# A change to a kernel

A Trainium2 kernel in Tile. Each change is traced through the code before it is run; then its result is given, and at the end why.

## The inputs

From the reference program:

~~~python
D_MODEL = 1024
BATCH = 1
SEQ = 256
DEPTH = 2
HEAD_DIM = 64
MIX_WIDTH = D_MODEL
A_HEADS = 4
DIFF_QK_DIM = HEAD_DIM // 2
DIFF_V_DIM = HEAD_DIM
B_HEADS = 6
C_HEADS = 6
DILATED_PATTERNS = ((128, 1), (512, 4), (2048, 16))
Q_BLOCK = 128
ROPE_THETA = 10000.0
D_FF = 2816
CONV_WIDTH = 3
NORM_EPS = 1e-6
SUBLN_EPS = 1e-5
FORGET_BIAS_INIT = 4.0
A_Q = A_HEADS * 2 * DIFF_QK_DIM
A_K = A_HEADS * 2 * DIFF_QK_DIM
A_V = A_HEADS * DIFF_V_DIM
B_W = B_HEADS * HEAD_DIM
C_W = C_HEADS * HEAD_DIM
IN_COLS = A_Q + A_K + A_V + 3 * B_W + 3 * C_W + C_HEADS
GRID_W = 64
EPS = 1e-6
NA_HEADS = 6
NA_WIN_H = 8
NA_WIN_W = 16
A_WIDTH = NA_HEADS * HEAD_DIM
MLA_HEADS = 6
MLA_Q_RANK = 256
MLA_KV_RANK = 128
MLA_NOPE = 64
MLA_ROPE = 32
MLA_QK = MLA_NOPE + MLA_ROPE
MLA_V = 64
B_WIDTH = MLA_HEADS * MLA_V
CONV_GROUPS = 4
CONV_CH = CONV_GROUPS * HEAD_DIM
CONV_W = 3
C_WIDTH = CONV_CH
D_MIX = A_WIDTH + B_WIDTH + C_WIDTH
IN_COLS_2 = sum(IN_SIZES)
N_EXPERTS = 16
EXPERT_FF = 1024
def setup_inputs(seed=0):
    out = dict(first_inputs(seed))
    for name, value in second_inputs(seed + 1).items():
        if name != "x":
            out[name + "_2"] = value
    return out
def setup_inputs(seed=0):
    import zlib
    import numpy as np
    out = dict(_drawn_inputs(seed))
    spreads = {}
    factors = {'g_attn': 3.952,
     'diff_lambda': 3.565,
     'subln_g': 5.825,
     'g_mlp': 3.276,
     'conv_b': 4.23,
     'q_norm_a_2': 3.117,
     'k_norm_a_2': 3.32,
     'cq_norm_2': 3.652,
     'q_norm_b_2': 3.806,
     'k_norm_b_2': 3.653,
     'b_router_2': 8.0}
    for name, (base, spread) in spreads.items():
        noise = np.random.default_rng([zlib.crc32(name.encode()), seed]).standard_normal(out[name].shape)
        drawn = base * np.exp(spread * noise) if base else spread * noise
        out[name] = jnp.asarray(drawn.astype(out[name].dtype))
    for name, factor in factors.items():
        out[name] = (out[name] * factor).astype(out[name].dtype)
    return out
~~~

## The kernel

This version passes the check below. Parts that the changes do not touch are left out, as marked.

~~~python
import math
from contextlib import ExitStack
import numpy as np
import concourse.bass as bass
import concourse.tile as tile
from concourse import mybir
from concourse._compat import with_exitstack
F32 = mybir.dt.float32
F32R = mybir.dt.float32r
AF = mybir.ActivationFunctionType
ALU = mybir.AluOpType
AX = mybir.AxisListType
D = 1024
T = 256
# ... lines 15 to 17 left out
NE = 16
NEG = -1.0e30
# ... lines 20 to 26 stand in the diff
        self.slot, self.shape, self.dt, self.ops = slot, tuple(shape), dt, ops
    def _with(self, shape, name, *args, **kw):
        return View(self.slot, shape, args[0] if name == "bitcast" else self.dt, self.ops + ((name, args, kw),))
    def __getitem__(self, idx):
        return self._with(np.broadcast_to(np.int8(0), self.shape)[idx].shape, "__getitem__", idx)
    def bitcast(self, dt):
        return self._with(self.shape, "bitcast", dt)
    def to_broadcast(self, shape):
        return self._with(shape, "to_broadcast", list(shape))
    def rearrange(self, pattern, **sizes):
        def parse(side):
            out, group = [], None
            for w in side.replace("(", " ( ").replace(")", " ) ").split():
                if w == "(":
                    group = []
                elif w == ")":
                    out.append(group)
                    group = None
                elif group is None:
                    out.append([w])
                else:
                    group.append(w)
            return out
        left, right = (parse(p) for p in pattern.split("->"))
        size = dict(sizes)
        for names, n in zip(left, self.shape):
            known = math.prod(size[w] for w in names if w in size)
            for w in names:
                if w not in size:
                    size[w] = n // known
        return self._with([math.prod(size[w] for w in g) for g in right], "rearrange", pattern, **sizes)
    def get(self):
        ap = self.slot.get()
        for name, args, kw in self.ops:
            ap = getattr(ap, name)(*args, **kw)
        return ap
class Slot:
# ... lines 64 to 70 stand in the diff
        return self.ap
class Part(Slot):
# ... lines 73 to 78 stand in the diff
class Engine:
    def __init__(self, program, key, real):
        self.program, self.key, self.real = program, key, real
    def __getattr__(self, name):
        call = getattr(self.real, name)
# ... lines 84 to 91 stand in the diff
        self.ops, self.bufs = [], {}
        self.exp_ops, self.silu_ops, self.load = [], [], None
    def tile(self, pool, shape, dt, name, tag, bufs):
        self.bufs[tag] = bufs
        slot = Slot(lambda: pool.tile(list(shape), dt, name=name, tag=tag, bufs=bufs), tag)
        return View(slot, shape, dt)
# ... lines 98 to 162 left out
        elif func in (AF.Exp, AF.Ln):
# ... lines 164 to 166 left out
        op.deps, op.slots = deps, []
# ... lines 168 to 179 left out
    def order(self):
        import bisect
        ops = self.ops
# ... lines 183 to 187 left out
        free = {tag: [0.0] * n for tag, n in self.bufs.items()}
        engines = {e: [] for e in self.LAG}
        clock = {e: 0.0 for e in self.LAG}
        for o in ops:
            if o.left == 0:
                engines[o.engine].append(o.index)
# ... lines 194 to 202 stand in the diff
        while len(out) < len(ops):
            while ops[oldest].start is not None:
                oldest += 1
            best = None
            for e, ready in engines.items():
                found, tried = None, 0
                for i in ready:
# ... lines 210 to 215 left out
                    for s in o.slots:
                        if not s.live:
                            need[s.tag] = need.get(s.tag, 0) + 1
# ... lines 219 to 226 stand in the diff
                    if not ok:
                        continue
# ... lines 229 to 254 left out
            clock[e] = end
            for s in o.slots:
# ... lines 257 to 268 stand in the diff
                if u.left == 0:
                    bisect.insort(engines[u.engine], u.index)
            out.append(o)
# ... lines 272 to 280 left out
def ring_plan():
    plan = []
    for l in range(DEPTH):
# ... lines 284 to 287 left out
        if l + 1 < DEPTH:
            plan += [("mod", l + 1, 0, i) for i in range(2)]
        plan += [("wout", l)]
        for h in range(2):
# ... lines 292 to 310 stand in the diff
def rows(w):
    k, m = w.shape
    return w.reshape(k // 128, 128, m).transpose(1, 0, 2).reshape(128, -1)
def pick(w, cols):
    padded = np.concatenate([w, np.zeros((w.shape[0], 1), w.dtype)], axis=1)
    return padded[:, cols]
def chunk_data(tag, I):
    kind, l = tag[0], tag[1]
# ... lines 319 to 337 left out
    if kind == "down":
        h, i = tag[2], tag[3]
        return blocks(I["w_down"][l][h * 1408:(h + 1) * 1408, i * 512:(i + 1) * 512])
# ... lines 341 to 354 stand in the diff
    return rows(I[{"eg": "w_gate_2", "eu": "w_up_2", "ed": "w_down_2"}[kind]][l, e])
def cols8(v):
# ... lines 357 to 359 left out
def vec1(I, l):
    return np.concatenate([
        cols8(I["g_attn"][l]), cols8(I["g_mlp"][l]),
        *[cols8(I["conv_w"][l, i]) for i in range(3)], cols8(I["conv_b"][l]),
        np.tile(I["subln_g"][l], 2)[:, None], rep(I["forget_bias"][l]),
# ... lines 365 to 377 stand in the diff
    [0, 8, 1, 1, 2, 1, 1, 1, 6, 8, 8, 16, 128]).tolist()
def na_bias(rpb):
# ... lines 380 to 384 left out
    off = kc[None] - c[:, None] + 15
# ... lines 386 to 388 left out
        idx = np.where(inside[:, None, :], ro[None, :, None] * 31 + off[:, None, :], 465)
        out.append(pad[:, idx].transpose(1, 0, 2, 3))
    return np.concatenate(out, axis=0).reshape(128, -1)
# ... lines 392 to 405 left out
    src = p // dim * dim + (p % dim + dim // 2) % dim
# ... lines 407 to 409 left out
def const_main():
    k = np.arange(128)
    tri = (k[:, None] <= k[None]).astype(np.float32)
# ... lines 413 to 422 stand in the diff
    off = diag + 128
    d = np.concatenate([off, diag], axis=1)
# ... lines 425 to 429 left out
    cb, sb = rope_tab(64)
    return np.concatenate([ca, sa, cb, sb, causal, lnc, swap_perm(64)], axis=1)
# ... lines 432 to 447 stand in the diff
        "cv": np.concatenate([cols8(I["c"][0]), cols8(I["g_final"])] + [cols8(I["b_mod"][l]) for l in range(2)], axis=1),
        "dl": np.concatenate([rep(I["diff_lambda"][l]) for l in range(2)], axis=1),
# ... lines 450 to 455 left out
def hybrid_kernel(ctx: ExitStack, tc: tile.TileContext, A, out, taps=None):
    nc = tc.nc
    prog = Program()
    V, S, PE, DMA = (Engine(prog, k, e) for k, e in
                     (("V", nc.vector), ("S", nc.scalar), ("PE", nc.tensor), ("D", nc.sync)))
    ringp = ctx.enter_context(tc.tile_pool(name="ringp", bufs=RING))
    res = ctx.enter_context(tc.tile_pool(name="res", bufs=1))
    wk = ctx.enter_context(tc.tile_pool(name="wk", bufs=6))
    sm = ctx.enter_context(tc.tile_pool(name="sm", bufs=8))
    ps = ctx.enter_context(tc.tile_pool(name="ps", bufs=2, space=bass.MemoryType.PSUM))
    uid = [0]
    def nm(s):
# ... lines 468 to 474 stand in the diff
        return prog.tile(sm, [128, 8], F32, nm("ti"), "ti", 12)[:, :n]
    def one_of(pool, shape, name, dt=F32):
        return prog.tile(pool, shape, dt, nm(name), name, 1)
    def psum(tag, bufs):
        return lambda: prog.tile(ps, [128, 512], F32, nm(tag), tag, bufs)
    acc, tps, sps, ops = psum("acc", 2), psum("tps", 2), psum("sps", 3), psum("ops", 1)
# ... lines 481 to 507 stand in the diff
                DMA.dma_start(taps[name][k], t)
    xT = one_of(res, [128, 8, T], "x")
    x8 = [View(Part(xT, (slice(None), k)), [128, T], F32) for k in range(8)]
# ... lines 511 to 517 stand in the diff
    DMA.dma_start(xT, A["x"].rearrange("p (k t) -> p k t", t=T), writes=x8)
    DMA.dma_start(cm, A["cm"])
    DMA.dma_start(pv, A["pv"])
# ... lines 521 to 534 stand in the diff
        hi = prog.tile(wk, [128, 512], F32R, nm("whi"), "whi", 3)
        lo = prog.tile(wk, [128, 512], F32R, nm("wlo"), "wlo", 3)
# ... lines 537 to 539 left out
    def proj(po, w, nk, xh, xl, m=128):
# ... lines 541 to 550 left out
    def proj_v(w, base, kstride, width, xh, xl, pv):
        per = 512 // width if width <= 256 else 1
        for k0 in range(0, 8, per):
            src = w[:, base + k0 * kstride:base + k0 * kstride + per * width]
            hi, lo = split(src, per * width)
            for k in range(k0, k0 + per):
                s = slice((k - k0) * width, (k - k0 + 1) * width)
                for b in range(2):
                    t = slice(b * 128, (b + 1) * 128)
# ... lines 560 to 566 stand in the diff
            if k % 2:
                V.tensor_mul(sq, t, t)
# ... lines 569 to 589 stand in the diff
    def norm_split(tiles, g, shift):
        pb = rms_bcast(tiles, D)
        xh, xl = hl_pair()
# ... lines 593 to 605 stand in the diff
        S.preload_act_table_set("natural_log_exp_and_others")
    V.memset(sct, 0.0)
# ... lines 608 to 623 left out
        po = acc()
# ... lines 625 to 631 left out
        row = [kb(), kb()]
# ... lines 633 to 644 left out
    def rope(src, cos, sin, perm, scale, n=slice(0, 128)):
        t1, t2 = kb(), kb()
        V.scalar_tensor_tensor(t1, src, scale, cos, op0=ALU.mult, op1=ALU.mult)
        V.scalar_tensor_tensor(t2, src, scale, sin, op0=ALU.mult, op1=ALU.mult)
# ... lines 649 to 656 left out
    def causal_scores(q, k, mask, fneg=None, ftok=None, heads=None):
        sp = [sps(), sps()]
        for b in (1, 0):
            n = 128 * (b + 1)
            o = 128 * b
            for i in range(2):
                PE.matmul(sp[i][:, o:o + n], q[i][:, b * 128:(b + 1) * 128], k[i][:, :n],
# ... lines 664 to 670 stand in the diff
        mx, nb, s4, r4 = tiny(4), tiny(4), tiny(4), tiny(4)
        for b in (1, 0):
            for i in range(2):
# ... lines 674 to 687 left out
    def attend(maps, vs, po, off=0):
        parts = []
# ... lines 690 to 698 left out
        for i, (o, t0, t1) in enumerate(parts):
            PE.matmul(po[o, :], vs(0, i), t0, start=True, stop=False)
        for i, (o, t0, t1) in enumerate(parts):
            PE.matmul(po[o, 128:256], vs(1, i), t1[:, :128], start=False, stop=True)
# ... lines 703 to 715 stand in the diff
        S.square(s[:parts], src)
        return s
    def first_layer(l):
        P = p1[l]
        M = mods[l]
        xh, xl = norm_split(x8, gain(l, P_GATT, M[0][:, 8:16]), M[0][:, 0:8])
# ... lines 722 to 744 left out
        def vhead(h):
            return lambda b, i: vt[b][(h + i) // 4][:, ((h + i) % 4) * 64:((h + i) % 4) * 64 + 64]
# ... lines 747 to 750 left out
        for c in range(2):
# ... lines 752 to 763 left out
            o = kb()
            S.copy(o, po)
# ... lines 766 to 772 stand in the diff
        v_half(1, w, 0)
        qk += [qk_block(w, 4 + j, 4 + j) for j in range(4)]
# ... lines 775 to 786 left out
        for c in range(3):
            po = full_pair(4, c, 4 + 2 * c, cf[:, C_LNC:C_LNC + 256])
            o = kb()
            S.copy(o, po)
# ... lines 791 to 807 stand in the diff
        V.scalar_tensor_tensor(az, z, -1.0, z, op0=ALU.mult, op1=ALU.min)
# ... lines 809 to 820 stand in the diff
        PE.matmul(fq[:, 6:12], tri, lf[:, 6:12], start=False, stop=True)
        ftok = one_of(sm, [128, 12], "ftok")
# ... lines 823 to 839 left out
        xh, xl = norm_split(x8, gain(l, P_GMLP, M[2][:, 0:8]), M[1][:, 8:16])
# ... lines 841 to 870 left out
        tap(f"mlp{l}", x8)
# ... lines 872 to 882 stand in the diff
                PE.matmul(sp[i][:, b * 256:(b + 1) * 256], q[i][:, b * 128:(b + 1) * 128], k[i],
                          start=True, stop=True)
        nb, s4, r4 = tiny(4), tiny(4), tiny(4)
        P4 = [kb() for _ in range(4)]
        if bias is None:
# ... lines 888 to 896 stand in the diff
                i, b = divmod(n, 2)
                V.tensor_tensor_reduce(P4[n], sp[i][:, b * 256:b * 256 + 256], bias(i, b), 1.0, FMIN,
# ... lines 899 to 902 left out
        po = ops()[:, :256]
# ... lines 904 to 922 left out
    def group_norm(os, n0, n, mh, ml, Q):
        pb = rms_bcast(os, n)
        for c, o in enumerate(os):
            V.scalar_tensor_tensor(o, o, Q[:, Q_ON + n0 + c:Q_ON + n0 + c + 1], pb, op0=ALU.mult, op1=ALU.mult)
# ... lines 927 to 1068 stand in the diff
            S.activation(aff[:, b], aff[:, b], AF.Exp, bias=nmx[:, b:b + 1], accum_out=s2[:, b:b + 1])
# ... lines 1070 to 1099 left out
        hh, hl = hl_pair()
        for b in range(2):
            for g in range(2):
                p = tps()
                for j in range(4):
# ... lines 1105 to 1132 stand in the diff
                    for j in range(4):
# ... lines 1134 to 1188 left out
~~~

## The check

Each version is built for the chip and then run in the instruction-level simulator with its race detector on. The run must end, and the outputs must be finite and agree with the reference within bounds. A version can fail by a data race, a semaphore race, a deadlock, NaN or inf, wrong values, a read of memory that it has not written, or a refusal by the build. The simulator fills memory that was never written with NaN and refuses most reads of bytes that still belong to an earlier tile. Tile gives a tile its slot at its first write; tiles of one tag take their slots in the order in which the code first writes them, while other ready work may be reordered; a deadlock over slots is found when the kernel is built.

## Change 1, to the kernel above

~~~diff
--- before.py
+++ after.py
@@ -20,7 +20,7 @@
 FMIN = -3.0e38
 EPS = 1e-6
 SUBLN_EPS = 1e-5
-RING = 4
+RING = 8
 PSUM_TAGS = ("acc", "tps", "sps", "ops")
 class View:
     def __init__(self, slot, shape, dt, ops=()):
@@ -64,7 +64,7 @@
     def __init__(self, make, tag):
         self.make, self.tag, self.ap = make, tag, None
         self.writers, self.readers, self.users, self.end = {}, [], 0, 0.0
-        self.live = self.queued = False
+        self.live, self.first, self.last = False, None, None
     def get(self):
         if self.ap is None:
             self.ap = self.make()
@@ -73,6 +73,14 @@
     def __init__(self, whole, index):
         super().__init__(lambda: whole.get()[index], None)
         self.live = True
+class Chunk:
+    def __init__(self, cols, tiles):
+        self.cols, self.tiles = cols, tiles
+    def __getitem__(self, idx):
+        a, b = idx[1].start, idx[1].stop
+        i = max(i for i in range(len(self.tiles)) if self.cols[i] <= a)
+        assert b <= self.cols[i + 1]
+        return self.tiles[i][idx[0], a - self.cols[i]:b - self.cols[i]]
 class Op:
     def __init__(self, **kw):
         self.__dict__.update(kw)
@@ -84,8 +92,7 @@
         return lambda *args, **kw: self.program.record(self.key, call, name, args, kw)
 class Program:
     LAG = {"PE": 230.0, "V": 120.0, "S": 130.0, "D": 2000.0}
-    WINDOW, NEAR, FAR = 4000, 200, 900
-    RESERVE = {"kb": 8}
+    WINDOW = 4000
     IN_ORDER = ("acc", "whi", "wlo", "ring")
     TICK, BUSY = 3413.0, 3060.0
     def __init__(self):
@@ -194,9 +201,14 @@
         queues = {tag: [] for tag in self.IN_ORDER}
         for o in ops:
             for s in o.slots:
-                if s.tag in queues and not s.queued:
-                    s.queued = True
-                    queues[s.tag].append(s)
+                if s.first is None:
+                    s.first = o.index
+                    if s.tag in queues:
+                        queues[s.tag].append(s)
+                s.last = o.index
+        held = {tag: np.zeros(len(ops) + 1, int) for tag in self.bufs}
+        for s in {s for o in ops for s in o.slots if s.tag is not None}:
+            held[s.tag][s.first:s.last + 1] += 1
         heads = dict.fromkeys(queues, 0)
         hot, columns, tick = False, 0.0, 0.0
         oldest, out = 0, []
@@ -219,8 +231,7 @@
                             if s.tag in queues and queues[s.tag][heads[s.tag]] is not s:
                                 ok = False
                     for tag, n in need.items():
-                        keep = self.RESERVE.get(tag, 0) if i > oldest + self.NEAR else 0
-                        if len(free[tag]) < n + keep or (keep and i > oldest + self.FAR):
+                        if len(free[tag]) < n or (i > oldest and held[tag][oldest:i].max() + n > self.bufs[tag]):
                             ok = False
                             break
                         t = max(t, free[tag][n - 1])
@@ -257,12 +268,14 @@
                 if not s.live:
                     s.live = True
                     free[s.tag].pop(0)
+                    held[s.tag][oldest:s.first] += 1
                     if s.tag in queues:
                         heads[s.tag] += 1
                 s.users -= 1
                 s.end = max(s.end, end + o.lag)
                 if s.users == 0 and s.tag is not None:
                     bisect.insort(free[s.tag], s.end)
+                    held[s.tag][oldest:s.last + 1] -= 1
             for u in o.users:
                 u.ready = max(u.ready, end + o.lag if u.deps[o] else t)
                 u.left -= 1
@@ -292,19 +305,20 @@
             plan += [("up", l, h, i) for i in range(3)]
             plan += [("down", l, h, i) for i in range(2)]
     for l in range(DEPTH_2):
-        plan += [("s", l, 0), ("s", l, 1), ("s", l, 2), ("wout2", l)]
+        plan += [("s", l, i) for i in range(5)] + [("wout2", l)]
         for e in range(NE):
             plan += [("eg", l, e), ("eu", l, e), ("ed", l, e)]
     return plan
-def chunk_cols(tag):
+S_COLS = (4096,), (4096,), (3584,), (3840,), (4096, 2048)
+def pieces(tag):
     kind = tag[0]
-    if kind == "up":
-        return (8, 8, 6)[tag[3]] * 1024
+    if kind == "up" and tag[3] == 2:
+        return 4096, 2048
     if kind == "down":
-        return 4 * 1408
+        return 2816, 2816
     if kind == "s":
-        return (8192, 5 * 1024 + 1920, 6 * 1024)[tag[2]]
-    return 8192
+        return S_COLS[tag[2]]
+    return 4096, 4096
 def blocks(w):
     k, m = w.shape
     return w.reshape(k // 128, 128, m // 128, 128).transpose(1, 2, 0, 3).reshape(128, -1)
@@ -341,14 +355,18 @@
     if kind == "s":
         w = I["w_in_2"][l]
         if tag[2] == 0:
-            return blocks(np.concatenate([w[:, 0:768], w[:, 1152:1408]], axis=1))
+            kr = pick(w, [-1] * 64 + list(range(1536, 1568)) + list(range(1552, 1568)) + list(range(1536, 1552)))
+            return blocks(np.concatenate([w[:, 1152:1536], kr], axis=1))
+        if tag[2] == 1:
+            return blocks(np.concatenate([w[:, 384:768], w[:, 0:128]], axis=1))
         if tag[2] == 2:
-            return blocks(w[:, 1568:2336])
-        uq = I["w_uq_2"][l].reshape(2, 128, 6, 96).transpose(1, 2, 0, 3).reshape(128, -1)
-        kv = I["w_ukv_2"][l].reshape(128, 6, 128)
-        kr = pick(w, [-1] * 64 + list(range(1536, 1568)) + [-1] * 32)
-        return np.concatenate([rows(w[:, 768:1152]), blocks(w[:, 1408:1536]), blocks(kr), uq,
-                               kv[:, :, :64].reshape(128, -1), kv[:, :, 64:].reshape(128, -1)], axis=1)
+            uq = I["w_uq_2"][l].reshape(2, 128, 6, 96)[..., list(range(96)) + list(range(80, 96)) + list(range(64, 80))]
+            return np.concatenate([blocks(w[:, 128:384]), uq.transpose(1, 2, 0, 3).reshape(128, -1)], axis=1)
+        if tag[2] == 3:
+            kv = I["w_ukv_2"][l].reshape(128, 6, 128)
+            return np.concatenate([rows(w[:, 768:1152]), kv[:, :, :64].reshape(128, -1),
+                                   kv[:, :, 64:].reshape(128, -1)], axis=1)
+        return blocks(np.concatenate([w[:, 1568:1824], w[:, 2080:2336], w[:, 1824:2080]], axis=1))
     if kind == "wout2":
         return blocks(I["w_out_2"][l])
     e = tag[2]
@@ -365,13 +383,13 @@
         rows(I["w_in"][l][:, 3072:3078])], axis=1)
 P_GATT, P_GMLP, P_CW, P_CB, P_SUB, P_FB, P_FZ, P1 = np.cumsum(
     [0, 8, 8, 66, 22, 1, 6, 48]).tolist()
-def pad128(v):
-    return np.concatenate([v, np.zeros(128 - v.size, v.dtype)])[:, None]
+def swap16(v):
+    return np.concatenate([v, v[80:96], v[64:80]])[:, None]
 def vec2(I, l):
     return np.concatenate([
         cols8(I["norm_mix_2"][l]), np.tile(I["q_norm_a_2"][l], 2)[:, None],
         np.tile(I["k_norm_a_2"][l], 2)[:, None], cols8(I["cq_norm_2"][l]), cols8(I["ckv_norm_2"][l]),
-        pad128(I["q_norm_b_2"][l]), pad128(I["k_norm_b_2"][l]),
+        swap16(I["q_norm_b_2"][l]), swap16(I["k_norm_b_2"][l]),
         *[cols8(I["conv_w_2"][l, i]) for i in range(3)], cols8(I["out_norm_2"][l]),
         cols8(I["norm_ffn_2"][l]), rep(I["b_router_2"][l]), rows(I["w_router_2"][l])], axis=1)
 Q_NM, Q_QA, Q_KA, Q_CQ, Q_CKV, Q_QB, Q_KB, Q_CW, Q_ON, Q_NF, Q_BR, Q_WR, P2 = np.cumsum(
@@ -413,10 +431,11 @@
     blk = (k[:, None] // 64 == k[None] // 64).astype(np.float32)
     return np.concatenate([
         np.eye(128, dtype=np.float32), tri, swap_perm(32), blk,
+        np.tile(np.eye(32, dtype=np.float32), (4, 2)),
         rep(np.arange(1, 33, dtype=np.float32)),
         rep(np.array([EPS, 1.0, 1e-6 * 64, 1e-6 * 96] +
                      [SUBLN_EPS / (1.0 - lam_init(l)) ** 2 for l in range(2)], np.float32))], axis=1)
-M_ID, M_TRI, M_PA, M_BLK, M_IOTA, M_EPS, MC = np.cumsum([0, 128, 128, 128, 128, 32, 6]).tolist()
+M_ID, M_TRI, M_PA, M_BLK, M_FOLD, M_IOTA, M_EPS, MC = np.cumsum([0, 128, 128, 128, 128, 64, 32, 6]).tolist()
 def const_first():
     i = np.arange(128)
     diag = i[:, None] - i[None]
@@ -432,16 +451,18 @@
 C_CA, C_SA, C_CB, C_SB, C_CAU, C_LNC, C_PB, CF = np.cumsum([0, 256, 256, 256, 256, 256, 256, 128]).tolist()
 def const_second():
     c, s = rope_tab(32, True)
-    return np.concatenate([c, s], axis=1)
+    return np.concatenate([np.ones((64, T), np.float32), c[:32], -s[:32]], axis=0)
 def pack(I):
     plan = ring_plan()
-    n = sum(128 * chunk_cols(t) for t in plan)
+    n = sum(128 * sum(pieces(t)) for t in plan)
     ring = np.empty(n, np.float32)
     at = 0
     for t in plan:
-        c = chunk_cols(t) * 128
-        ring[at:at + c].reshape(128, -1)[...] = chunk_data(t, I)
-        at += c
+        data, col = chunk_data(t, I), 0
+        for c in pieces(t):
+            ring[at:at + 128 * c].reshape(128, c)[...] = data[:, col:col + c]
+            at += 128 * c
+            col += c
     x = I["x"][0].T.reshape(8, 128, T).transpose(1, 0, 2).reshape(128, -1)
     out = {
         "ring": ring, "x": x,
@@ -468,7 +489,7 @@
         uid[0] += 1
         return f"{s}_{uid[0]}"
     def kb(dt=F32):
-        return prog.tile(res, [128, 256], dt, nm("kb"), "kb", 29)
+        return prog.tile(res, [128, 256], dt, nm("kb"), "kb", 26)
     def tiny(n):
         if n > 8:
             return prog.tile(sm, [128, 16], F32, nm("tz"), "tz", 3)[:, :n]
@@ -481,27 +502,26 @@
     plan = ring_plan()
     state = {"at": 0, "off": 0}
     ahead = []
-    def prefetch(parts=1):
+    def prefetch():
         tag = plan[state["at"]]
-        ahead.append((tag, fetch(*tag, parts=parts)))
+        ahead.append((tag, fetch(*tag)))
     def chunk(*tag):
         if not ahead:
             prefetch()
         got, t = ahead.pop(0)
         assert got == tag, (got, tag)
         return t
-    def fetch(*tag, parts=1):
-        assert plan[state["at"]] == tag, (plan[state["at"]], tag)
-        n = chunk_cols(tag)
-        o = state["off"]
+    def fetch(*tag):
         state["at"] += 1
-        state["off"] += 128 * n
-        t = prog.tile(ringp, [128, 8192], F32, nm("ring"), "ring", RING)
-        src = A["ring"][o:o + 128 * n].rearrange("(p f) -> p f", p=128)
-        for i in range(parts):
-            c = slice(i * n // parts, (i + 1) * n // parts)
-            DMA.dma_start(t[:, c], src[:, c])
-        return t
+        cols, tiles = [0], []
+        for n in pieces(tag):
+            o = state["off"]
+            state["off"] += 128 * n
+            t = prog.tile(ringp, [128, 4096], F32, nm("ring"), "ring", RING)
+            DMA.dma_start(t[:, :n], A["ring"][o:o + 128 * n].rearrange("(p f) -> p f", p=128))
+            cols.append(cols[-1] + n)
+            tiles.append(t)
+        return Chunk(cols, tiles)
     def tap(name, tiles):
         if taps and name in taps:
             for k, t in enumerate(tiles):
@@ -511,7 +531,7 @@
     cv = one_of(res, [128, 16 + 48 * 2], "cv")
     cm = one_of(res, [128, MC], "cm")
     pv = one_of(res, [128, 2 * (P1 + P2)], "pv")
-    cf = one_of(res, [128, CF], "cst")
+    cf = one_of(res, [128, 2304], "cst")[:, :CF]
     dl = kb()
     DMA.dma_start(cv, A["cv"])
     prefetch()
@@ -521,14 +541,22 @@
     DMA.dma_start(dl, A["dl"])
     prefetch()
     DMA.dma_start(cf, A["cf"])
-    prefetch(parts=2)
+    prefetch()
     ident = cm[:, M_ID:M_ID + 128]
     tri = cm[:, M_TRI:M_TRI + 128]
     one = cm[:, M_EPS + 1:M_EPS + 2]
     ones = one.to_broadcast([128, 128])
     permA = cm[:, M_PA:M_PA + 128]
     blk64 = cm[:, M_BLK:M_BLK + 128]
+    fold = cm[64:128, M_FOLD:M_FOLD + 64]
     iota = cm[:, M_IOTA:M_IOTA + 32]
+    pair6 = one_of(res, [128, 6], "pair6")
+    pick6 = one_of(res, [128, 6], "pick6", F32R)[:38]
+    V.tensor_add(pair6, ident[:, 0:6], ident[:, 6:12])
+    V.tensor_add(pick6, ident[:38, 0:6], ident[:38, 32:38])
+    part = one_of(res, [128, 3], "part", F32R)[:64]
+    for i, n in enumerate((1, 4, 2)):
+        V.tensor_scalar(part[:, i:i + 1], one[:64], n / 32.0, None, op0=ALU.mult)
     def epsc(i, n=128):
         return cm[:n, M_EPS + i:M_EPS + i + 1]
     def split(src, n):
@@ -560,7 +588,7 @@
                     PE.matmul(pv[b], xh[k][:, t], lo[:, s], start=(k == 0), stop=False)
                     PE.matmul(pv[b], xl[k][:, t], hi[:, s], start=False, stop=False)
                     PE.matmul(pv[b], xh[k][:, t], hi[:, s], start=False, stop=(k == 7))
-    def rms_bcast(tiles, n):
+    def sum_squares(tiles, n, rhs=None):
         p = tps()
         for k, t in enumerate(tiles):
             sq = kb()
@@ -569,21 +597,32 @@
             else:
                 S.square(sq, t)
             for b in range(2):
-                PE.matmul(p[:, b:b + 1], sq[:, b * 128:(b + 1) * 128], one,
+                PE.matmul(p[:, b * n:(b + 1) * n], sq[:, b * 128:(b + 1) * 128], one if rhs is None else rhs[:, k],
                           start=(k == 0 and b == 0), stop=(k == len(tiles) - 1), skip_group_check=True)
-        r = tiny(2)
-        S.activation(r, p[:, 0:2], AF.Ln, scale=1.0 / n, bias=epsc(0))
-        u, t = tiny(2), tiny(2)
-        V.tensor_scalar(u, p[:, 0:2], -0.5 / n, -0.5 * EPS, op0=ALU.mult, op1=ALU.add)
+        return p
+    def rsqrt(v, scale, eps):
+        r, u, t = tiny(2), tiny(2), tiny(2)
+        if eps is None:
+            S.activation(r, v, AF.Ln, scale=scale)
+            V.tensor_scalar(u, v, -0.5 * scale, None, op0=ALU.mult)
+        else:
+            S.activation(r, v, AF.Ln, scale=scale, bias=epsc(0))
+            V.tensor_scalar(u, v, -0.5 * scale, -0.5 * eps, op0=ALU.mult, op1=ALU.add)
         S.activation(r, r, AF.Exp, scale=-0.5)
         V.tensor_mul(t, u, r)
         V.tensor_mul(t, t, r)
         V.scalar_tensor_tensor(r, t, 1.5, r, op0=ALU.add, op1=ALU.mult)
-        pb = tps()
+        return r
+    def token_rows(r, m=128):
+        p = tps()
         for b in range(2):
-            PE.matmul(pb[:, b * 128:(b + 1) * 128], r[:, b:b + 1].to_broadcast([128, 128]), ident,
+            PE.matmul(p[:m, b * 128:(b + 1) * 128], r[:, b:b + 1].to_broadcast([128, m]), ident,
                       start=True, stop=True)
-        return pb[:, :256]
+        return p[:m, :256]
+    def rms_token(tiles, n):
+        return rsqrt(sum_squares(tiles, 1)[:, 0:2], 1.0 / n, EPS)
+    def rms_bcast(tiles, n):
+        return token_rows(rms_token(tiles, n))
     def hl_pair():
         t = [prog.tile(res, [128, T], F32R, nm("h"), "h", 16) for _ in range(16)]
         return t[:8], t[8:]
@@ -593,13 +632,9 @@
         for k in range(8):
             t = kb()
             V.scalar_tensor_tensor(t, tiles[k], g[:, k:k + 1], pb, op0=ALU.mult, op1=ALU.mult)
-            if shift is None:
-                S.copy(xh[k], t)
-                V.tensor_sub(xl[k], t, xh[k].bitcast(F32))
-            else:
-                S.activation(xh[k], t, AF.Identity, bias=shift[:, k:k + 1])
-                V.scalar_tensor_tensor(xl[k], t, shift[:, k:k + 1], xh[k].bitcast(F32),
-                                       op0=ALU.add, op1=ALU.subtract)
+            S.activation(xh[k], t, AF.Identity, bias=shift[:, k:k + 1])
+            V.scalar_tensor_tensor(xl[k], t, shift[:, k:k + 1], xh[k].bitcast(F32),
+                                   op0=ALU.add, op1=ALU.subtract)
         return xh, xl
     sct = one_of(res, [128, 8, 32], "sct")
     def log_exp_set():
@@ -664,7 +699,7 @@
                           start=True, stop=fneg is None)
             if fneg is not None:
                 for i in range(2):
-                    PE.matmul(sp[i][:, o:o + n], ident[0:6, heads + i:heads + i + 1].to_broadcast([6, 128]),
+                    PE.matmul(sp[i][:, o:o + n], pick6[:, heads + i:heads + i + 1].to_broadcast([38, 128]),
                               fneg[:, :n], start=False, stop=True)
         pa, pb_, pc = kb(), kb(), kb()
         dst = [(pc[:, 0:128], 0), (pc[:, 128:256], 1), (pa, 2), (pb_, 3)]
@@ -703,13 +738,18 @@
     def split_f32(dst_h, dst_l, src):
         S.copy(dst_h, src)
         V.tensor_sub(dst_l, src, dst_h.bitcast(F32))
-    def rstd_part(sq, mat, epsi, scale_n, parts=128):
-        p = tps()
+    def rstd_part(sq, mat, scale_n, epsi=None, extra=None):
+        p = tps()[:, :256]
         for j, s in enumerate(sq):
-            PE.matmul(p[:parts, :256], mat[:parts, :parts] if mat is not None else one[:parts].to_broadcast([parts, parts]), s[:parts], start=(j == 0), stop=(j == len(sq) - 1))
+            PE.matmul(p, ones if mat is None else mat, s, start=(j == 0), stop=(extra is None and j == len(sq) - 1))
+        if extra is not None:
+            PE.matmul(p, *extra, start=False, stop=True)
         r = kb()
-        S.activation(r[:parts], p[:parts, :256], AF.Ln, scale=scale_n, bias=epsc(epsi, parts))
-        S.activation(r[:parts], r[:parts], AF.Exp, scale=-0.5)
+        if epsi is None:
+            S.activation(r, p, AF.Ln, scale=scale_n)
+        else:
+            S.activation(r, p, AF.Ln, scale=scale_n, bias=epsc(epsi))
+        S.activation(r, r, AF.Exp, scale=-0.5)
         return r
     def square(src, parts=128):
         s = kb()
@@ -766,7 +806,7 @@
             sq = kb()
             V.tensor_mul(sq, o, o)
             g2 = 1.0 - lam_init(l)
-            r = rstd_part([sq], blk64, 4 + l, 1.0 / 64 / g2 ** 2)
+            r = rstd_part([sq], blk64, 1.0 / 64 / g2 ** 2, 4 + l)
             V.scalar_tensor_tensor(o, o, P[:, P_SUB:P_SUB + 1], r, op0=ALU.mult, op1=ALU.mult)
             otf.append(o)
         w = chunk("p", l, 1)
@@ -791,17 +831,19 @@
             otf.append(o)
         qk += [qk_block(w, j, 8 + j) for j in range(2, 8)]
         zps = tps()
-        wf = kb(F32R)[:, :96].rearrange("p (a k) -> p a k", a=2)
-        S.copy(wf[:, 0], P[:, P_FZ:P_FZ + 48])
-        V.tensor_sub(wf[:, 1], P[:, P_FZ:P_FZ + 48], wf[:, 0].bitcast(F32))
-        n = 0
+        wf = kb(F32R)[:, :96].rearrange("p (k a h) -> p k a h", k=8, a=2)
+        wz = P[:, P_FZ:P_FZ + 48].rearrange("p (k h) -> p k h", k=8)
+        S.copy(wf[:, :, 0], wz)
+        V.tensor_sub(wf[:, :, 1], wz, wf[:, :, 0].bitcast(F32))
         for k in range(8):
-            for a, b_ in ((xh, 1), (xl, 0), (xh, 0)):
-                for b in range(2):
-                    PE.matmul(zps[:, b * 6:b * 6 + 6], a[k][:, b * 128:(b + 1) * 128],
-                              wf[:, b_, k * 6:k * 6 + 6], start=(n == 0), stop=(n >= 46),
-                              skip_group_check=True)
-                    n += 1
+            wk12 = wf[:, k].rearrange("p a h -> p (a h)")
+            PE.matmul(zps[:12, :256], wk12, xh[k], start=(k == 0), stop=False, skip_group_check=True)
+            PE.matmul(zps[:6, :256], wk12[:, 0:6], xl[k], start=False, stop=(k == 7), skip_group_check=True)
+        zt = kb()
+        S.copy(zt[:12], zps[:12, :256])
+        zps = tps()
+        for b in range(2):
+            PE.matmul(zps[:, b * 6:b * 6 + 6], zt[:12, b * 128:(b + 1) * 128], pair6[:12], start=True, stop=True)
         z, az, lf = tiny(12), tiny(12), tiny(12)
         V.tensor_add(z.rearrange("p (b h) -> p b h", b=2), zps[:, 0:12].rearrange("p (b h) -> p b h", b=2),
                      P[:, None, P_FB:P_FB + 6].to_broadcast([128, 2, 6]))
@@ -809,12 +851,18 @@
         S.activation(az, az, AF.Exp)
         S.activation(az, az, AF.Ln, bias=1.0)
         V.scalar_tensor_tensor(lf, z, 0.0, az, op0=ALU.min, op1=ALU.subtract)
+        lw = kb()[:, :76].rearrange("p (b h) -> p b h", b=2)
+        V.memset(lw, 0.0)
+        for o in (0, 32):
+            V.tensor_copy(lw[:, :, o:o + 6], lf.rearrange("p (b h) -> p b h", b=2))
         fp = tps()
-        PE.matmul(fp[:6, 0:128], lf[:, 0:6], tri, start=True, stop=True)
-        PE.matmul(fp[:6, 128:256], lf[:, 0:6], ones, start=True, stop=False)
-        PE.matmul(fp[:6, 128:256], lf[:, 6:12], tri, start=False, stop=True)
-        fneg = kb()[:6]
-        S.activation(fneg, fp[:6, 0:256], AF.Copy, scale=-1.0)
+        PE.matmul(fp[:38, 0:128], lw[:, 0], tri, start=True, stop=True)
+        PE.matmul(fp[:38, 128:256], lw[:, 0], ones, start=True, stop=False)
+        PE.matmul(fp[:38, 128:256], lw[:, 1], tri, start=False, stop=True)
+        fneg = kb(F32R)[:38]
+        S.activation(fneg, fp[:38, :256], AF.Copy, scale=-1.0)
+        V.scalar_tensor_tensor(fneg[32:38], fp[32:38, :256], -1.0, fneg[32:38].bitcast(F32),
+                               op0=ALU.mult, op1=ALU.subtract)
         fq = tps()
         PE.matmul(fq[:, 0:6], tri, lf[:, 0:6], start=True, stop=True)
         PE.matmul(fq[:, 6:12], ones, lf[:, 0:6], start=True, stop=False)
@@ -872,11 +920,7 @@
     mod_round(0, 0)
     for l in range(DEPTH):
         first_layer(l)
-    pb = rms_bcast(x8, D)
-    for k in range(8):
-        V.scalar_tensor_tensor(x8[k], x8[k], cv[:, 8 + k:9 + k], pb, op0=ALU.mult, op1=ALU.mult)
-    tap("first", x8)
-    def soft_pair(q, k, v, bias):
+    def soft_pair(q, k, v, bias, rq=None):
         sp = [sps(), sps()]
         for b in range(2):
             for i in range(2):
@@ -888,9 +932,10 @@
             for i in range(2):
                 V.tensor_reduce(nb[:, 2 * i:2 * i + 2], sp[i].rearrange("p (b k) -> p b k", b=2), AX.X, ALU.max,
                                 negate=True)
+            V.tensor_mul(nb, nb, rq)
             for n in range(4):
                 S.activation(P4[n], sp[n // 2][:, (n % 2) * 256:(n % 2) * 256 + 256], AF.Exp,
-                             bias=nb[:, n:n + 1], accum_out=s4[:, n:n + 1])
+                             bias=nb[:, n:n + 1], scale=rq[:, n:n + 1], accum_out=s4[:, n:n + 1])
         else:
             mx = tiny(4)
             for n in range(4):
@@ -927,142 +972,186 @@
             split_f32(mh[n0 + c], ml[n0 + c], o)
     def second_layer(l):
         Q = p2[l]
-        nbt = one_of(res, [128, 4, 384], "cst")
-        DMA.dma_start(nbt, A["nb"][l][:, :1536].rearrange("p (h k) -> p h k", h=4))
-        nb = [[nbt[:, h, 128:384], nbt[:, h, 0:256]] for h in range(4)]
-        for h in range(4, 6):
-            nb.append([kb(), kb()])
-            for b in range(2):
-                o = h * 384 + 128 - 128 * b
-                DMA.dma_start(nb[h][b], A["nb"][l][:, o:o + 256])
-        xh, xl = norm_split(x8, Q[:, Q_NM:Q_NM + 8], None)
-        w = chunk("s", l, 0)
-        def block(j):
+        nbt = one_of(res, [128, 6, 384], "cst")
+        DMA.dma_start(nbt, A["nb"][l].rearrange("p (h k) -> p h k", h=6))
+        nb = [[nbt[:, h, 128:384], nbt[:, h, 0:256]] for h in range(6)]
+        xh, xl = hl_pair()
+        if l == 0:
+            gf = cv[:, 8:16]
+            g, two = tiny(8), one_of(sm, [128, 8, 2], "two")
+            V.tensor_mul(g, gf, Q[:, Q_NM:Q_NM + 8])
+            V.tensor_copy(two[:, :, 0], one.to_broadcast([128, 8]))
+            V.tensor_mul(two[:, :, 1], gf, gf)
+        else:
+            g = Q[:, Q_NM:Q_NM + 8]
+        for k in range(8):
+            S.activation(xh[k], x8[k], AF.Copy, scale=g[:, k:k + 1])
+            V.scalar_tensor_tensor(xl[k], x8[k], g[:, k:k + 1], xh[k].bitcast(F32), op0=ALU.mult, op1=ALU.subtract)
+        ms = tiny(2)
+        if l == 0:
+            p = sum_squares(x8, 2, two)
+            V.tensor_scalar(ms, p[:, 0:4:2], EPS / D, EPS * EPS, op0=ALU.mult, op1=ALU.add)
+            V.scalar_tensor_tensor(ms, p[:, 1:4:2], 1.0 / D, ms, op0=ALU.mult, op1=ALU.add)
+            rfin = rsqrt(p[:, 0:4:2], 1.0 / D, EPS)
+        else:
+            p = sum_squares(x8, 1)
+            V.tensor_scalar(ms, p[:, 0:2], 1.0 / D, EPS, op0=ALU.mult, op1=ALU.add)
+        rt = rsqrt(ms, 1.0, None)
+        pm = token_rows(ms, 64)
+        em = kb(F32R)[:64]
+        S.activation(em, pm, AF.Copy, scale=64 * EPS)
+        V.scalar_tensor_tensor(em[32:64], pm[32:64], 64 * EPS, em[32:64].bitcast(F32), op0=ALU.mult, op1=ALU.subtract)
+        eps_term = [(part[:, i:i + 1].to_broadcast([64, 128]), em) for i in range(3)]
+        rb, rb2 = kb(), kb()
+        pr = token_rows(rt)
+        S.copy(rb, pr)
+        S.square(rb2, pr)
+        if l == 0:
+            pr = token_rows(rfin)
+            for k in range(8):
+                V.scalar_tensor_tensor(x8[k], x8[k], gf[:, k:k + 1], pr, op0=ALU.mult, op1=ALU.mult)
+            tap("first", x8)
+        def block(w, j):
             po = acc()[:, :256]
             proj(po, w[:, j * 1024:(j + 1) * 1024], 8, xh, xl)
             return po
-        qa, ka = [], []
-        for n in range(6):
-            po = block(n)
-            isq = n < 3
-            r = rstd_part([square(po)], blk64, 2 if isq else 0, 1.0 if isq else 1.0 / 64)
-            t = kb()
-            g = Q_QA if isq else Q_KA
-            V.scalar_tensor_tensor(t, po, Q[:, g:g + 1], r, op0=ALU.mult, op1=ALU.mult)
-            (qa if isq else ka).append(t)
+        w = chunk("s", l, 0)
         cq = []
-        for n in range(6, 8):
-            po = block(n)
+        for n in range(2):
+            po = block(w, n)
             t = kb()
             S.copy(t, po)
             cq.append(t)
+        r = rstd_part([square(t) for t in cq], None, 1.0 / 256, extra=eps_term[1])
+        for j in range(2):
+            V.scalar_tensor_tensor(cq[j], cq[j], Q[:, Q_CQ + j:Q_CQ + j + 1], r, op0=ALU.mult, op1=ALU.mult)
+        po = block(w, 2)
+        ckv = kb()
+        r = rstd_part([square(po)], None, 1.0 / 128, extra=eps_term[2])
+        V.scalar_tensor_tensor(ckv, po, Q[:, Q_CKV:Q_CKV + 1], r, op0=ALU.mult, op1=ALU.mult)
+        po = block(w, 3)
+        kr, gq, ksq, krot = kb(), kb(), [kb() for _ in range(2)], kb()
+        DMA.dma_start(gq, A["cs"])
+        V.tensor_mul(kr[64:128], po[64:128], rb[64:128])
+        for t in ksq:
+            S.square(t[64:96], kr[64:96])
+        V.scalar_tensor_tensor(kr[64:128], kr[64:128], Q[64:128, Q_KB:Q_KB + 1], gq[64:128],
+                               op0=ALU.mult, op1=ALU.mult)
+        p = tps()
+        PE.matmul(p[64:128, :256], fold, kr[64:128], start=True, stop=True)
+        S.copy(krot[64:128], p[64:128, :256])
+        V.tensor_scalar(gq, gq, Q[:, Q_QB:Q_QB + 1], None, op0=ALU.mult)
+        V.tensor_scalar(gq[:64], gq[:64], Q[:64, Q_KB:Q_KB + 1], None, op0=ALU.mult)
+        def normed(po, g, isq):
+            r = rstd_part([square(po)], blk64, 1.0 if isq else 1.0 / 64, extra=eps_term[0])
+            t = kb()
+            V.scalar_tensor_tensor(t, po, Q[:, g:g + 1], r, op0=ALU.mult, op1=ALU.mult)
+            return t
         w = chunk("s", l, 1)
-        va = []
+        ka = [normed(block(w, n), Q_KA, False) for n in range(3)]
+        qa = [normed(block(w, 3), Q_QA, True)]
+        w2 = chunk("s", l, 2)
+        qa += [normed(block(w2, n), Q_QA, True) for n in range(2)]
+        w = chunk("s", l, 3)
+        va, vb = [], []
         pv = [acc(), acc()]
         proj_v(w, 0, 384, 384, xh, xl, [pv[0][:, :384], pv[1][:, :384]])
+        t2 = kb()
         for b in range(2):
-            t1, t2 = kb(), kb()
-            S.copy(t1, pv[b][:, :256])
-            V.tensor_copy(t2[:, :128], pv[b][:, 256:384])
-            va.append((t1, t2))
+            t1, c = kb(), slice(b * 128, (b + 1) * 128)
+            S.activation(t1, pv[b][:, :256], AF.Copy, scale=rt[:, b:b + 1])
+            V.tensor_scalar(t2[:, c], pv[b][:, 256:384], rt[:, b:b + 1], None, op0=ALU.mult)
+            va.append((t1, t2[:, c]))
+        t2 = kb()
+        for b in range(2):
+            po = acc()
+            t1, c = kb(), slice(b * 128, (b + 1) * 128)
+            PE.matmul(po[:, :384], ckv[:, c], w[:, 3456:3840], start=True, stop=True)
+            S.copy(t1, po[:, :256])
+            V.tensor_copy(t2[:, c], po[:, 256:384])
+            vb.append((t1, t2[:, c]))
         def vhead(vs, h0):
             return lambda b, i: vs[b][(h0 + i) // 4][:, ((h0 + i) % 4) * 64:((h0 + i) % 4) * 64 + 64]
-        oas = []
+        def mla_pair(c):
+            q, k = [], []
+            ps_ = tps()
+            for i in range(2):
+                h = 2 * c + i
+                po = acc()[:, :256]
+                for j in range(2):
+                    o = 2048 + (h * 2 + j) * 128
+                    PE.matmul(po, w2[:, o:o + 128], cq[j], start=(j == 0), stop=(j == 1))
+                sq, t = square(po[:96], 96), kb()
+                V.tensor_mul(t, po, gq)
+                q.append(t)
+                for b in range(2):
+                    PE.matmul(ps_[:, 2 * i + b:2 * i + b + 1], sq[:96, b * 128:(b + 1) * 128], one[:96],
+                              start=True, stop=True)
+            rq = tiny(4)
+            S.activation(rq, ps_[:, 0:4], AF.Ln, bias=epsc(3))
+            S.activation(rq, rq, AF.Exp, scale=-0.5)
+            for i in range(2):
+                h = 2 * c + i
+                po = acc()[:64, :256]
+                PE.matmul(po, w[:, 3072 + h * 64:3136 + h * 64], ckv, start=True, stop=True)
+                sq, t = ksq[i], kb()
+                S.square(sq[:64], po)
+                r = rstd_part([sq[:96]], one[:96].to_broadcast([96, 128]), 1.0 / 96, 0)
+                V.tensor_mul(t[:64], po, r[:64])
+                V.tensor_mul(t[64:128], krot[64:128], r[64:128])
+                k.append(t)
+            return soft_pair(q, k, vhead(vb, 2 * c), None, rq)
+        oas, obs = [], []
         for c in range(3):
             q = [qa[c][64 * i:64 * i + 64] for i in range(2)]
             k = [ka[c][64 * i:64 * i + 64] for i in range(2)]
             oas.append(soft_pair(q, k, vhead(va, 2 * c), lambda i, b: nb[2 * c + i][b]))
-        r = rstd_part([square(t) for t in cq], None, 0, 1.0 / 256)
-        for j in range(2):
-            V.scalar_tensor_tensor(cq[j], cq[j], Q[:, Q_CQ + j:Q_CQ + j + 1], r, op0=ALU.mult, op1=ALU.mult)
-        po = block(3)
-        ckv = kb()
-        r = rstd_part([square(po)], None, 0, 1.0 / 128)
-        V.scalar_tensor_tensor(ckv, po, Q[:, Q_CKV:Q_CKV + 1], r, op0=ALU.mult, op1=ALU.mult)
-        po = block(4)
-        kr = kb()
-        S.copy(kr[64:96], po[64:96])
-        def mla_norm(src, g, isq):
-            r = rstd_part([square(src, 96)], None, 3 if isq else 0, 1.0 if isq else 1.0 / 96, 96)
-            t = kb()
-            V.scalar_tensor_tensor(t[:96], src, Q[:96, g:g + 1], r[:96], op0=ALU.mult, op1=ALU.mult)
-            t1, t2 = kb(), kb()
-            V.tensor_mul(t1[64:96], t[64:96], rt[0][64:96])
-            V.tensor_mul(t2[64:96], t[64:96], rt[1][64:96])
-            p = tps()
-            PE.matmul(p[64:96, :256], permA[64:96, 64:96], t2[64:96], start=True, stop=True)
-            V.tensor_add(t[64:96], p[64:96, :256], t1[64:96])
-            return t[:96]
-        u0 = 5 * 1024
-        vb = []
-        for b in range(2):
-            po = acc()
-            PE.matmul(po[:, :384], ckv[:, b * 128:(b + 1) * 128], w[:, u0 + 1536:u0 + 1920],
-                      start=True, stop=True)
-            t1, t2 = kb(), kb()
-            S.copy(t1, po[:, :256])
-            V.tensor_copy(t2[:, :128], po[:, 256:384])
-            vb.append((t1, t2))
-        rt = [kb(), kb()]
-        for i in range(2):
-            DMA.dma_start(rt[i], A["cs"][:, i * 256:(i + 1) * 256])
-        obs = []
-        for c in range(3):
-            qb, kbh = [], []
-            for h in (2 * c, 2 * c + 1):
-                po = acc()
-                for j in range(2):
-                    o = u0 + (h * 2 + j) * 96
-                    PE.matmul(po[:96, :256], w[:, o:o + 96], cq[j], start=(j == 0), stop=(j == 1))
-                qb.append(mla_norm(po[:96, :256], Q_QB, True))
-                po = acc()
-                o = u0 + 1152 + h * 64
-                PE.matmul(po[:64, :256], w[:, o:o + 64], ckv, start=True, stop=True)
-                kraw = kb()
-                V.tensor_copy(kraw[:64], po[:64, :256])
-                S.copy(kraw[64:96], kr[64:96])
-                kbh.append(mla_norm(kraw[:96], Q_KB, False))
-            obs.append(soft_pair(qb, kbh, vhead(vb, 2 * c), None))
-        w = chunk("s", l, 2)
+            obs.append(mla_pair(c))
+        w = chunk("s", l, 4)
         hc = []
         for n in range(6):
-            po = block(n)
+            po = block(w, n)
             t = kb()
-            if n < 4:
-                S.copy(t, po)
-                hc.append(t)
-            else:
-                V.tensor_mul(t, po, hc[n - 4])
-                cw = [Q[:, Q_CW + 2 * a + n - 4:Q_CW + 2 * a + n - 3] for a in range(3)]
+            if n < 2:
+                V.tensor_mul(t, po, rb2)
+            elif n < 4:
+                V.tensor_mul(t, po, hc[n - 2])
+                cw = [Q[:, Q_CW + 2 * a + n - 2:Q_CW + 2 * a + n - 1] for a in range(3)]
                 y = kb()
                 S.activation(y, t, AF.Copy, scale=cw[1])
                 V.scalar_tensor_tensor(y[:, 1:], t[:, :255], cw[0], y[:, 1:], op0=ALU.mult, op1=ALU.add)
                 V.scalar_tensor_tensor(y[:, :255], t[:, 1:], cw[2], y[:, :255], op0=ALU.mult, op1=ALU.add)
-                V.tensor_mul(hc[n - 4], hc[n - 2], y)
+                t = y
+            else:
+                V.tensor_mul(t, po, rb)
+                V.tensor_mul(hc[n - 2], hc[n - 2], t)
+            hc.append(t)
+        ocs = hc[2:4]
         mh, ml = hl_pair()
         group_norm(oas, 0, 384, mh, ml, Q)
         group_norm(obs, 3, 384, mh, ml, Q)
-        group_norm(hc[0:2], 6, 256, mh, ml, Q)
+        group_norm(ocs, 6, 256, mh, ml, Q)
         w = chunk("wout2", l)
         for m in range(8):
             po = acc()[:, :256]
             proj(po, w[:, m * 1024:(m + 1) * 1024], 8, mh, ml)
             V.tensor_add(x8[m], po, x8[m])
         tap(f"mix{l}", x8)
-        pb = rms_bcast(x8, D)
         hn = []
         for k in range(8):
             t = kb()
-            V.scalar_tensor_tensor(t, x8[k], Q[:, Q_NF + k:Q_NF + k + 1], pb, op0=ALU.mult, op1=ALU.mult)
+            V.tensor_scalar(t, x8[k], Q[:, Q_NF + k:Q_NF + k + 1], None, op0=ALU.mult)
             hn.append(t)
+        rt = rms_token(x8, D)
         lg = tps()
         for b in range(2):
             for k in range(8):
                 PE.matmul(lg[:, b * 16:b * 16 + 16], hn[k][:, b * 128:(b + 1) * 128],
                           Q[:, Q_WR + 16 * k:Q_WR + 16 * k + 16], start=(k == 0), stop=(k == 7))
         aff, sel = one_of(sm, [128, 2, 16], "aff"), one_of(sm, [128, 2, 16], "sel")
-        V.tensor_add(aff, lg[:, :32].rearrange("p (b e) -> p b e", b=2),
-                     Q[:, None, Q_BR:Q_BR + 16].to_broadcast([128, 2, 16]))
+        for b in range(2):
+            V.scalar_tensor_tensor(aff[:, b], lg[:, b * 16:b * 16 + 16], rt[:, b:b + 1], Q[:, Q_BR:Q_BR + 16],
+                                   op0=ALU.mult, op1=ALU.add)
         nmx, s2, r2 = tiny(2), tiny(2), tiny(2)
         V.tensor_reduce(nmx, aff, AX.X, ALU.max, negate=True)
         for b in range(2):
@@ -1105,28 +1194,28 @@
                     PE.transpose(p[:, j * 128:(j + 1) * 128], hn[g * 4 + j][:, b * 128:(b + 1) * 128], ident)
                 for j in range(2):
                     n, s = b * 4 + g * 2 + j, slice(j * 256, (j + 1) * 256)
-                    split_f32(hh[n], hl[n], p[:, s])
-        xs = []
-        for d in range(8):
-            s = slice(d % 2 * 128, d % 2 * 128 + 128)
-            ts = []
-            for h in range(2):
+                    S.activation(hh[n], p[:, s], AF.Copy, scale=rt[:, b:b + 1])
+                    V.scalar_tensor_tensor(hl[n], p[:, s], rt[:, b:b + 1], hh[n].bitcast(F32),
+                                           op0=ALU.mult, op1=ALU.subtract)
+        xs = [[], []]
+        for h in range(2):
+            for d in range(8):
+                s = slice(d % 2 * 128, d % 2 * 128 + 128)
                 po = acc()
                 for b in range(2):
                     PE.matmul(po[:, :256], hl[b * 4 + d // 2][:, s], OH[b][h], start=(b == 0), stop=False)
                     PE.matmul(po[:, :256], hh[b * 4 + d // 2][:, s], OH[b][h], start=False, stop=(b == 1))
                 t = kb()
-                if h:
+                if d % 2:
                     S.copy(t, po[:, :256])
                 else:
                     V.tensor_copy(t, po[:, :256])
-                ts.append(t)
-            xs.append(ts)
+                xs[h].append(t)
         yj = [sps(), sps(), sps(), ops()]
         for e in range(NE):
             wg = chunk("eg", l, e)
             wu = chunk("eu", l, e)
-            xe = [xs[k][e // 8][:, (e % 8) * 32:(e % 8) * 32 + 32] for k in range(8)]
+            xe = [xs[e // 8][k][:, (e % 8) * 32:(e % 8) * 32 + 32] for k in range(8)]
             gu = acc()
             for h, wx in enumerate((wg, wu)):
                 for k in range(8):
~~~

### Trace

1. Hunks in order.
- `RING` 4→8; ring tiles [128,8192]→[128,4096]; `Chunk` maps columns onto pieces.
- Scheduler: `RESERVE` replaced by `held[tag]` counts from `first`/`last`.
- `ring_plan`/`pieces`/`chunk_data`/`pack`: five "s" chunks, `S_COLS`.
- `swap16`, `M_FOLD` (64 columns), `const_second` now [128,256].
- "kb" 29→26 bufs; "cst" width 2304.
- New `pair6`, `pick6` (F32R, 38 rows), `part` (F32R), `fold`.
- `sum_squares`/`rsqrt`/`token_rows` ("tps"); `rstd_part` gains `extra`.
- Layer 1: forget logits via `zps[:12]`, `lw`, `fneg[:38]`.
- Final norm folded into `second_layer`; `soft_pair` gains `rq`.
- `second_layer` rewritten; router and `hh/hl` scaled by `rt`; `xs[h][d]`.

2. Space per partition. Ring: 8×16384 = 131072 B, as 4×32768 before. "kb" drops 3072 B. "cst": CF = 6×256+128 = 1664 floats → 2304, plus 2560 B. `cm` plus 256 B; `pair6`, `pick6`, `part`, `two` a few dozen bytes each before padding. The net is near zero; the total cannot be formed from the printed lines.

3. Do slices cross a piece? `assert b <= self.cols[i + 1]`. Sizes: s0 = 384+128 columns ×8 = 4096; s1 512×8 = 4096; s2 2048+6×2×128 = 3584; s3 3072+384+384 = 3840; s4 768×8 = 6144 = 4096+2048. "down": 11×128 = 1408 per block, two per 2816 piece. `w2[:, o:o+128]`: first o = 2048, last 2048+11×128 = 3456, ending 3584. `w[:, 3072+h*64:...]` ends at 3456, where V begins. Slices in the first-layer "p" chunks are left out. Every printed slice fits.

4. Ring slots. `w2` and `w` (s3) stay live through `mla_pair`: two of eight. Experts: eg, eu, ed take six pieces. Room remains.

5. "kb" count in program order, limit 26. At the first `soft_pair`: rb, rb2, cq×2, ckv, gq, ksq×2, krot = 9; ka 3, qa 3 → 15; va 3, vb 3 → 21. `em` died at the last `normed`. P4 adds 4 once `qa[0]` and `ka[0]` are read for the last time → 23; its output and any transposed copies are in lines left out. After pair 0, qa[0], ka[0] free, oas[0] held: 20. `mla_pair(0)` adds q×2, k×2 → 24, plus r = 25 briefly, then P4: 28 if all four coexist with q and k. Does it? q and k are last read by the score matmuls, before P4 is first written; they free first: 20+4 = 24 plus unseen tiles. Trip c=1 starts at 21, trip c=2 loses cq and the last tile of va. Expert stage: hn dies at the transposes; `xs` 16. The peak near 26 depends on lines 904–922, which are left out.

6. "ti" (12 bufs): `rt` is read last at `va`; g, ms, r,u,t twice: 8 at most. The second `rt` lives through the router lines to `hh`, one extra slot.

7. PSUM accumulation, `sum_squares(x8, 2, two)`. Only k=0,b=0 has start. The Trainium skill, PSUM — Partial Sum Buffer, states that a start clears the bank's bits on its quadrants and a later non-start write overwrites where the bit is clear; b=1 columns 2:4 overwrite at k=0 and add afterwards. Columns 0,2 are Σx², 1,3 Σ(gf·x)², matching `p[:, 0:4:2]` and `p[:, 1:4:2]`.
`zps`: k=0 start on rows 0:12 sets bits; `zps[:6]` adds xl·hi; k=1..7 add. Rows 0:6 + rows 6:12 are summed by `pair6[:12]` (ident columns j and 6+j). `fp`: the start at 128:256 clears bits, not data, of finished 0:128.

8. "tps" has 2 slots. l=0: p held until `rfin`; pm takes the second, freed by `em`; then pr. In `mla_pair`, `ps_` is freed by the Ln before `rstd_part`. "acc": po live while `rstd_part` uses tps only. No third slot is needed.

9. Unwritten reads. `V.tensor_add(pick6, ident[:38, 0:6], ident[:38, 32:38])` writes 38 rows; both inputs start at partition 0. `lw` is memset first; rows 6:32 of fp are zero. `ksq[i]`: rows 64:96 from `S.square(t[64:96], kr[64:96])`, rows 0:64 from `S.square(sq[:64], po)`, read as `sq[:96]`. `krot[64:128]` written by `S.copy`. `kr[64:128]` written before use; the square precedes the in-place scale in program order. `gq` fully loaded by DMA. `t2` halves both written. All covered.

10. `fneg` hi/lo. Rows 32:38 repeat rows 0:6; the stt writes −fp − hi = lo. `pick6` column h selects rows h and 32+h. The SBUF input and output start at 32; the other input is PSUM, one PSUM input only. `em` likewise: rows 0:32 hi, 32:64 lo; `part` n/32 sums 32 of each: n×64·EPS·ms = 64, 256, 128 × EPS·ms for indices 0, 1, 2, matching `eps_term[0]` (heads), [1] (cq, 1/256), [2] (ckv, 1/128). q with scale 1.0 gives (64·mean)^−½, the old 1/8 factor.

11. Folded norm. x' = x·gf·rfin; mean(x'²)+EPS = rfin²·[B/D + EPS(A/D+EPS)] = rfin²·ms. So norm = x·gf·g/√ms, and `rt` = ms^−½. x8 is rescaled after xh/xl and the sums read it. `rsqrt` Newton: r(1.5 − 0.5·v·r²).

12. RoPE by folding. kr rows 64:96 = x, 96:128 = halves swapped; `swap16` gains follow; `gq` rows 64:96 cos, 96:128 −s. `fold` = tile(eye32,(4,2)) rows 64:128: out[m] = kr[m%32] + kr[32+m%32], duplicated. Old: out[m] = x[m]c + x[src m]·s[src m]. New uses −s[m] on x[src m]; equal if s[src m] = −s[m], a signed table. `rope_tab(32, True)` is left out; the old permutation matmul with `swap_perm` suggests the sign lives in s. q: q·cos on 64:96 and q_swap·(−s) on 96:128 dot the duplicated krot, giving rot(q)·rot(k). `gq[:64]` carries both gains; the kr multiply reads `gq` before the rescale. Operands and output start at partition 64, tile (64,64).

13. `rq`. Columns 2i+b; `nb` index 2i+b, n//2 = i, n%2 = b. exp(rq·s − rq·max), rq > 0. Ln(Σq²+96e-6) supplies 1/√96. Matches.

14. Conv. Old order A=1568, B=1824, C=2080: y = conv(C·A), out B·y. New: A, C, B. n=2,3: C·A·rb². At n=4: `hc[2] *= po·rb`; `ocs = hc[2:4]`. Same product.

15. Legality of F32R. `pick6`/`fneg` and `part`/`em` are both F32R, K = 38 and 64. In `rstd_part` an fp32 group ends with an F32R matmul; `causal_scores` mixes likewise. `wk12` gives M = 12 and 6, N = 256. The Trainium skill does not say whether broadcast F32R stationaries are allowed. `S.activation(xh[k], x8[k], AF.Copy, scale=g[...])` uses a pointer scale; `nbt` reuses "cst" after `cf`'s last first-layer read.

16. Weighing. No printed line gives a certain fault. Possible, in order: a slot shortage on "kb" at 26, met at build; a refusal of an F32R broadcast operand; the sine sign. The riskiest new access is `sq[:96]` of `ksq[i]`, closed by `S.square(t[64:96], kr[64:96])` and `S.square(sq[:64], po)`. The version is expected to pass.

Verdict before the run: it passes the check (chance of passing: 66 in 100).

### Result

The version failed with a data race.

~~~text
PsumBankConflict: PSUM bank conflict (core 0): PE WRITE(sps_382_1466) and the earlier PE WRITE(sps_382_1466) both use PSUM bank 4, partitions 0-31, and nothing orders them: the earlier instruction is PE instruction #659 and engine PE is only synchronized with PE instructions through #652. PSUM collision: two Tensor Engine matmuls from different row tiles (stationary operands at SBUF partitions 0 and 64, tiling mode 64x128) write the same PSUM bank quadrant (partitions 0-127 and 0-127) without ordering. The PE array runs different row tiles of one tiling mode concurrently; on trn2 this is NRT error 1004 (PSUM_COLLISION) at 4 or more fp32 columns per matmul and silently wrong sums at 1-2 columns.
Prior Instruction I-1499 :  PE Matmult out=[dt.float32@sps_382_1466_set+128:[[512, 128], [1, 256]]] in=[dt.float32r@kb_362_1489_set:[[256, 38], [1, 256]], dt.float32r@pick6_14_138_set+1:[[6, 38], [0, 128]]] start_tensor_calc=False stop_tensor_calc=True tile_size=(64, 128) tile_position=(0, 0) 
Current Instruction I-1501 :  PE Matmult out=[dt.float32@sps_382_1466_set:[[512, 128], [1, 128]]] in=[dt.float32@kb_340_1379_set+16384:[[256, 64], [1, 128]], dt.float32@kb_322_1180_set+16384:[[256, 64], [1, 128]]] start_tensor_calc=True stop_tensor_calc=False tile_size=(64, 128) tile_position=(64, 0) 
~~~

## Trying a fix

The message names two Tensor Engine writes to bank 4: the prior I-1499, K = 38 from `pick6` at row tile (0, 0), and the current I-1501, K = 64 at row tile (64, 0). Both have tile size (64, 128). In `causal_scores`, I-1499 is the decay matmul of b = 1, i = 1 into `sp[1][:, 128:384]`; I-1501 is the score matmul of b = 0, i = 1 into `sp[1][:, 0:128]`. Queue order does not order different row tiles of one mode. The old K = 6 gave a different tiling mode; placing the low half at row 32 made K = 38, hence a 64-row tile. The repair here keeps both halves but leaves that mode. Starting the low half at 64 makes K = 70, a full-height tile. Reordering matmuls would still leave both row tiles in one bank.

~~~diff
--- before.py
+++ after.py
@@ -552,7 +552,7 @@
     iota = cm[:, M_IOTA:M_IOTA + 32]
     pair6 = one_of(res, [128, 6], "pair6")
-    pick6 = one_of(res, [128, 6], "pick6", F32R)[:38]
+    pick6 = one_of(res, [128, 6], "pick6", F32R)[:70]
     V.tensor_add(pair6, ident[:, 0:6], ident[:, 6:12])
-    V.tensor_add(pick6, ident[:38, 0:6], ident[:38, 32:38])
+    V.tensor_add(pick6, ident[:70, 0:6], ident[:70, 64:70])
     part = one_of(res, [128, 3], "part", F32R)[:64]
     for i, n in enumerate((1, 4, 2)):
@@ -700,5 +700,5 @@
             if fneg is not None:
                 for i in range(2):
-                    PE.matmul(sp[i][:, o:o + n], pick6[:, heads + i:heads + i + 1].to_broadcast([38, 128]),
+                    PE.matmul(sp[i][:, o:o + n], pick6[:, heads + i:heads + i + 1].to_broadcast([70, 128]),
                               fneg[:, :n], start=False, stop=True)
         pa, pb_, pc = kb(), kb(), kb()
@@ -852,15 +852,15 @@
         S.activation(az, az, AF.Ln, bias=1.0)
         V.scalar_tensor_tensor(lf, z, 0.0, az, op0=ALU.min, op1=ALU.subtract)
-        lw = kb()[:, :76].rearrange("p (b h) -> p b h", b=2)
+        lw = kb()[:, :140].rearrange("p (b h) -> p b h", b=2)
         V.memset(lw, 0.0)
-        for o in (0, 32):
+        for o in (0, 64):
             V.tensor_copy(lw[:, :, o:o + 6], lf.rearrange("p (b h) -> p b h", b=2))
         fp = tps()
-        PE.matmul(fp[:38, 0:128], lw[:, 0], tri, start=True, stop=True)
-        PE.matmul(fp[:38, 128:256], lw[:, 0], ones, start=True, stop=False)
-        PE.matmul(fp[:38, 128:256], lw[:, 1], tri, start=False, stop=True)
-        fneg = kb(F32R)[:38]
-        S.activation(fneg, fp[:38, :256], AF.Copy, scale=-1.0)
-        V.scalar_tensor_tensor(fneg[32:38], fp[32:38, :256], -1.0, fneg[32:38].bitcast(F32),
+        PE.matmul(fp[:70, 0:128], lw[:, 0], tri, start=True, stop=True)
+        PE.matmul(fp[:70, 128:256], lw[:, 0], ones, start=True, stop=False)
+        PE.matmul(fp[:70, 128:256], lw[:, 1], tri, start=False, stop=True)
+        fneg = kb(F32R)[:70]
+        S.activation(fneg, fp[:70, :256], AF.Copy, scale=-1.0)
+        V.scalar_tensor_tensor(fneg[64:70], fp[64:70, :256], -1.0, fneg[64:70].bitcast(F32),
                                op0=ALU.mult, op1=ALU.subtract)
         fq = tps()
~~~

K = 70 exceeds 64 rows, so the decay matmul should take a 128-row tile and share no tiling mode with the scores. Columns 6:64 of each half of `lw` are zero, and so are rows 6:64 of `fneg` and `pick6`, so the sum is unchanged. `lw` uses 140 of 256 columns; no tile or slot is added. The build had already passed. What remains is the unexecuted second layer, above all the folded norm and the sine sign of `gq`. Chance of passing: 80 in 100.

The patched version passed the check.

The run confirms that the decay matmul with K = 70 no longer races with the scores, and that the second layer and the values pass; the patched version was not run on a chip. The patch cures the fault, keeping both F32R halves of `fneg`. That K = 6 had another mode is inferred from the first version's pass, and that K = 70 takes a 128-row tile from the patched version's pass; no message prints either tile size.

## Why change 1 failed

The Trainium skill, PSUM — Partial Sum Buffer, gives the rule: two TensorE writes from different row tiles of one tiling mode into one bank × quadrant collide when nothing orders them; accesses must be kept apart by bank and quadrant, not by address. It measured error 1004 at four or more fp32 columns per matmul; these write 256 and 128, so the fault is not one of the simulator alone. Before the change, `ident[0:6, ...]` likely ran in a smaller mode than the scores.

The trace in hindsight. Step 10 checked `pick6` only for values ("`pick6` column h selects rows h and 32+h"), and step 15 only for dtype and contraction size ("K = 38 and 64"). Neither asked whether TensorE writes into one bank are ordered; step 7 never visited "sps". No step listed the row tile of each matmul into `sp[i]`. The diff showed K going from 6 to 38, always from partition 0, for both values of i, and the kernel prints the loop `for b in (1, 0)` around it. The slicing of q and k is left out, but heads paired at `64 * i:64 * i + 64` in `second_layer` should have raised the question of a row tile at 64.

Step 16 was wrong to expect a pass, to name `sq[:96]` of `ksq[i]` as the riskiest new access and to leave the bias matmul out of its list of possible faults. The "kb" shortage, the F32R refusal and the wrong sine sign that step 16 feared did not occur: the patched version keeps 26 bufs, the broadcast F32R operands and `-s[:32]`, and passes.

To carry over. When a change alters the contraction size, start partition, output bank or place in the order of a matmul that shares a PSUM bank with other matmuls, write down each one's row tile and tiling mode in issue order. Writes from two row tiles of one mode to one bank × quadrant need a wait or an explicit drain between them. Otherwise give each row tile its own bank, put both matmuls on the same row tile, or, as here, let one of them take a tile that spans both.
